# A change to a kernel

A Trainium2 kernel in raw Bass. Each change is traced through the code before it is run; then its result is given, and at the end why.

## The inputs

From the reference program:

~~~python
D_MODEL = 1024
BATCH = 1
SEQ = 1024
DEPTH = 2
GRID_W = 64
CTX_LEN = 256
HEAD_DIM = 64
GROUP_HEADS = 4
GROUP_WIDTH = GROUP_HEADS * HEAD_DIM
N_MIXERS = 4
MIX_WIDTH = N_MIXERS * GROUP_WIDTH
KV_HEADS = 2
KV_GROUPS = GROUP_HEADS // KV_HEADS
KV_WIDTH = KV_HEADS * HEAD_DIM
GDN_CONV = 3
GDN_CHUNK = 64
HGRN_CHUNK = 16
Q_BLOCK = 128
WINDOW = 128
ROPE_THETA = 10000.0
D_FF = 2816
FFN_CONV = 3
N_MOD = 6
EPS = 1e-6
NEG = -1e30
F32 = jnp.float32
IN_SIZES = (
    3 * GROUP_WIDTH,
    GROUP_WIDTH,
    2 * GROUP_HEADS,
    2 * GROUP_HEADS,
    GROUP_WIDTH,
    2 * KV_WIDTH,
    GROUP_WIDTH,
    2 * KV_WIDTH,
    GROUP_WIDTH,
    2 * GROUP_WIDTH,
    GROUP_WIDTH,
    GROUP_WIDTH,
)
IN_WIDTH = sum(IN_SIZES)
kernel_name = 'hybrid_parallel_heads_dit_block'
_drawn_inputs = setup_inputs
def setup_inputs(seed: int = 0) -> dict:
    key = jax.random.key(seed)
    ks = jax.random.split(key, 25)
    def normal(k, shape, scale):
        return jax.random.normal(k, shape, F32) * scale
    def gain(k, shape):
        return 1.0 + 0.05 * jax.random.normal(k, shape, F32)
    dt = jnp.exp(jax.random.uniform(ks[14], (DEPTH, 2, GROUP_HEADS), F32, math.log(1e-3), math.log(1e-1)))
    return {
        'x': normal(ks[0], (BATCH, SEQ, D_MODEL), 1.0),
        'c': normal(ks[1], (BATCH, D_MODEL), 1.0),
        'ctx': normal(ks[2], (BATCH, CTX_LEN, D_MODEL), 1.0),
        'c_ctx': normal(ks[3], (D_MODEL,), 1.0),
        'ada_w': normal(ks[4], (DEPTH, D_MODEL, N_MOD * D_MODEL), D_MODEL ** -0.5),
        'ada_b': normal(ks[5], (DEPTH, N_MOD * D_MODEL), 0.02),
        'norm_pre_mix': gain(ks[6], (DEPTH, D_MODEL)),
        'norm_post_mix': gain(ks[7], (DEPTH, D_MODEL)),
        'norm_pre_ffn': gain(ks[8], (DEPTH, D_MODEL)),
        'norm_post_ffn': gain(ks[9], (DEPTH, D_MODEL)),
        'w_in': normal(ks[10], (DEPTH, D_MODEL, IN_WIDTH), D_MODEL ** -0.5),
        'w_out': normal(ks[11], (DEPTH, MIX_WIDTH, D_MODEL), MIX_WIDTH ** -0.5),
        'gdn_conv_w': normal(ks[12], (DEPTH, GDN_CONV, 3 * GROUP_WIDTH), GDN_CONV ** -0.5),
        'gdn_a_log': jnp.log(jax.random.uniform(ks[13], (DEPTH, 2, GROUP_HEADS), F32, 1.0, 16.0)),
        'gdn_dt_bias': dt + jnp.log(-jnp.expm1(-dt)),
        'gdn_norm': gain(ks[15], (DEPTH, HEAD_DIM)),
        'attn_q_norm': gain(ks[16], (DEPTH, HEAD_DIM)),
        'attn_k_norm': gain(ks[17], (DEPTH, HEAD_DIM)),
        'swa_sink': normal(ks[18], (DEPTH, GROUP_HEADS), 0.5),
        'hgrn_lb_raw': normal(ks[19], (DEPTH, 2, GROUP_WIDTH), 0.5),
        'hgrn_norm': gain(ks[20], (DEPTH, HEAD_DIM)),
        'ffn_w_up': normal(ks[21], (DEPTH, D_MODEL, 2 * D_FF), D_MODEL ** -0.5),
        'ffn_conv_w': normal(ks[22], (DEPTH, FFN_CONV, 2 * D_FF), FFN_CONV ** -0.5),
        'ffn_conv_b': normal(ks[23], (DEPTH, 2 * D_FF), 0.02),
        'ffn_w_down': normal(ks[24], (DEPTH, D_FF, D_MODEL), D_FF ** -0.5),
    }
def setup_inputs(seed=0):
    import zlib
    import numpy as np
    out = dict(_drawn_inputs(seed))
    spreads = {}
    factors = {'gdn_norm': 2.953,
     'attn_q_norm': 8.0,
     'attn_k_norm': 8.0,
     'swa_sink': 59.076,
     'hgrn_lb_raw': 7.213,
     'hgrn_norm': 2.904,
     'ffn_conv_b': 4.096}
    for name, (base, spread) in spreads.items():
        noise = np.random.default_rng([zlib.crc32(name.encode()), seed]).standard_normal(out[name].shape)
        drawn = base * np.exp(spread * noise) if base else spread * noise
        out[name] = jnp.asarray(drawn.astype(out[name].dtype))
    for name, factor in factors.items():
        out[name] = (out[name] * factor).astype(out[name].dtype)
    return out
~~~

## The kernel

This version passes the check below. Parts that the changes do not touch are left out, as marked.

~~~python
from contextlib import ExitStack
import numpy as np
import concourse.bass as bass
from concourse import mybir
ALU = mybir.AluOpType
ACT = mybir.ActivationFunctionType
F32 = mybir.dt.float32
U32 = mybir.dt.uint32
AX_X = mybir.AxisListType.X
P = 128
D_MODEL = 1024
SEQ = 1024
CTX = 256
T = SEQ + CTX
DEPTH = 2
HD = 64
H = 4
KD = D_MODEL // P
NT = T // P
# ... lines 20 to 25 left out
LEVELS = 7
T_GDN, T_Z, T_BQ, T_BK, T_BV, T_CQ, T_CK, T_CV, T_HQ, T_HF, T_HI, T_HG, T_BETA = (
    0, 6, 8, 10, 11, 12, 14, 15, 16, 18, 22, 24, 26)
N_IN = 27
# ... lines 30 to 35 left out
V_GCONV = V_POST_FFN + KD
# ... lines 37 to 44 left out
V_LB = V_DTB + 1
V_SINK = V_LB + DEPTH * 4
NV = V_SINK + H
C_IDENT = 0
C_ONES = C_IDENT + P
# ... lines 50 to 59 left out
SEGS = ((0, 512), (512, 512), (1024, 256))
# ... lines 61 to 90 left out
def consume(eng, sem, n=1):
    eng.wait_ge(sem, n)
    eng.sem_inc(sem, -n)
def settle(eng, ins, own):
    ins.then_inc(own, 1)
    consume(eng, own)
def publish(eng, ins, own, *sems):
    settle(eng, ins, own)
    for s in sems:
        eng.sem_inc(s, 1)
class Chip:
# ... lines 102 to 107 left out
    def sb(self, stack, name, shape, dt=F32):
        return stack.enter_context(self.nc.sbuf_tensor(f"{name}_{self.count}", shape, dt))
    def banks(self, stack, name, n):
        return stack.enter_context(self.nc.psum_tensor(f"{name}_{self.count}", [P, n * 512], F32))
    def sem(self, stack, name):
        return stack.enter_context(self.nc.semaphore(f"{name}_{self.count}"))
    def sems(self, stack, name, n):
        return [self.sem(stack, f"{name}{i}") for i in range(n)]
    def const(self, col, n=P):
        return self.consts[:, col:col + n]
    def vec(self, col, n=1):
        return self.vecs[:, col:col + n]
# ... lines 120 to 123 left out
def load_phase(k, a):
    with k.phase() as st:
        loaded, own = k.sem(st, "loaded"), k.sem(st, "own")
        with k.nc.Block() as block:
            @block.sync
            def _(sp):
                sp.dma_start(k.consts[:, :], a["consts"][:, 0:N_MIX]).then_inc(loaded, 16)
# ... lines 131 to 136 left out
def modulation_phase(k, a, layer):
    n_it = N_MOD * D_MODEL // 512
    with k.phase() as st:
        w = k.sb(st, "ada_w", [P, 2, KD, 512])
        ps = [k.banks(st, f"mod_ps{s}", 1) for s in range(2)]
# ... lines 142 to 144 left out
        own = k.sem(st, "own")
        with k.nc.Block() as block:
# ... lines 147 to 165 left out
            def _(dve):
                for s in range(2):
                    dve.sem_inc(w_free[s], 1)
                    dve.sem_inc(ps_free[s], 1)
                consume(dve, vec_in, 16)
                with dve.Fori(0, n_it // 2) as i:
                    for s in range(2):
                        consume(dve, ps_full[s])
                        dve.sem_inc(w_free[s], 1)
                        cols = bass.ds((i * 2 + s) * 4, 4)
# ... lines 176 to 180 left out
                for m, col in ((1, V_PRE_MIX), (4, V_PRE_FFN)):
                    part = k.mods[:, m * KD:(m + 1) * KD, :]
                    settle(dve, dve.tensor_scalar(part, part, 1.0, None, ALU.add), own)
                    settle(dve, dve.tensor_tensor(part, part, widen(k.vec(col, KD), 2), ALU.mult), own)
                for m, col in ((2, V_POST_MIX), (5, V_POST_FFN)):
                    part = k.mods[:, m * KD:(m + 1) * KD, :]
                    settle(dve, dve.tensor_tensor(part, part, widen(k.vec(col, KD), 2), ALU.mult), own)
                lb0, lb1 = k.vec(V_LB, 4), k.vec(V_LB + 4, 4)
# ... lines 189 to 191 left out
                else:
                    settle(dve, dve.tensor_tensor(k.lb[:, 0:4], lb1, lb0, ALU.subtract), own)
                for s in range(2):
                    consume(dve, w_free[s])
        own_a, go, back = k.sem(st, "own_a"), k.sem(st, "go"), k.sem(st, "back")
        with k.nc.Block() as block:
            @block.scalar
            def _(act):
# ... lines 200 to 205 stand in the diff
    return [(0, SEQ, 0)] + ([(SEQ, n, 1)] if n > SEQ else [])
def row_factor(k, st, dve, act_sems, ps, r, n, own, width, eps=EPS):
    settle(dve, dve.tensor_scalar(r[:, 0:n], ps[:, 0:n], 1.0 / width, eps, ALU.mult, ALU.add), own)
    publish(dve, dve.reciprocal(r[:, 0:n], r[:, 0:n]), own, act_sems)
def norm_phase(k, n, m_shift, m_scale, spill=None):
    with k.phase() as st:
        sq = k.sb(st, "sq", [P, 2, T])
        acc = k.sb(st, "acc", [P, T])
        r = k.sb(st, "r", [P, T])
        ps = k.banks(st, "ps", 3)
        sq_full, sq_free = k.sems(st, "sq_full", 2), k.sems(st, "sq_free", 2)
        acc_pe, sum_dve, inv_act, root_dve = (k.sem(st, s) for s in ("acc_pe", "sum_dve", "inv_act", "root_dve"))
        scaled = k.sem(st, "scaled")
        own_a, own_v, spilled = k.sem(st, "own_a"), k.sem(st, "own_v"), k.sem(st, "spilled")
        with k.nc.Block() as block:
            @block.scalar
            def _(act):
# ... lines 223 to 228 left out
                for t in range(KD):
                    consume(act, scaled)
                    for lo, hi, s in token_parts(n):
                        last = act.activation(k.hT[:, t, lo:hi], k.hT[:, t, lo:hi], ACT.Identity,
                                              bias=k.mods[:, m_shift * KD + t, s:s + 1])
                settle(act, last, own_a)
            @block.vector
            def _(dve):
                for t in range(KD):
                    consume(dve, sq_full[t % 2])
                    if t == 0:
                        ins = dve.tensor_copy(acc[:, 0:n], sq[:, 0, 0:n])
                    else:
                        ins = dve.tensor_tensor(acc[:, 0:n], acc[:, 0:n], sq[:, t % 2, 0:n], ALU.add)
# ... lines 243 to 251 left out
                for t in range(KD):
                    for lo, hi, s in token_parts(n):
                        ins = dve.scalar_tensor_tensor(k.hT[:, t, lo:hi], k.xT[:, t, lo:hi],
                                                       k.mods[:, m_scale * KD + t, s:s + 1], r[:, lo:hi],
                                                       ALU.mult, ALU.mult)
                        if hi < n:
                            ins.then_inc(own_v, 1)
                            consume(dve, own_v)
                    ins.then_inc(scaled, 1)
            @block.tensor
            def _(pe):
# ... lines 263 to 266 left out
                mm.then_inc(sum_dve, 1)
# ... lines 268 to 274 left out
        for lo, width in SEGS:
# ... lines 276 to 279 left out
def input_projection_phase(k, a, layer):
    with k.phase() as st:
        w = k.sb(st, "w_in", [P, 2, KD, P])
        out = k.sb(st, "rows", [P, 2, T])
        ps = [k.banks(st, f"ps{s}", 3) for s in range(2)]
        w_full, w_free = k.sems(st, "w_full", 2), k.sems(st, "w_free", 2)
        ps_full, ps_free = k.sems(st, "ps_full", 2), k.sems(st, "ps_free", 2)
        out_free = k.sems(st, "out_free", 2)
        own = k.sem(st, "own")
# ... lines 289 to 292 left out
        def multiply(pe, s):
            consume(pe, w_full[s], 16)
            consume(pe, ps_free[s])
            products(pe, ps[s], w[:, s], k.hT, KD, T).then_inc(ps_full[s], 1)
        def collect(act, s, tile):
            consume(act, ps_full[s])
            act.sem_inc(w_free[s], 1)
            consume(act, out_free[s], 16)
            publish(act, act.activation(out[:, s, :], ps[s][:, 0:T], ACT.Copy), own, ps_free[s])
            act.dma_start(k.rows[tile], out[:, s, :]).then_inc(out_free[s], 16)
        with k.nc.Block() as block:
# ... lines 304 to 316 left out
            def _(act):
                for s in range(2):
                    act.sem_inc(w_free[s], 1)
                    act.sem_inc(ps_free[s], 1)
                    act.sem_inc(out_free[s], 16)
# ... lines 322 to 329 left out
def matmul_into_phase(k, w_dram, n_k, rhs, dest, n, add):
    with k.phase() as st:
        w = k.sb(st, "w", [P, 2, n_k, P])
        ps = [k.banks(st, f"ps{s}", 3) for s in range(2)]
        w_full, w_free = k.sems(st, "w_full", 2), k.sems(st, "w_free", 2)
        ps_full, ps_free = k.sems(st, "ps_full", 2), k.sems(st, "ps_free", 2)
        own = k.sem(st, "own")
        with k.nc.Block() as block:
# ... lines 338 to 344 left out
            def _(pe):
                with pe.Fori(0, KD // 2) as i:
                    for s in range(2):
                        consume(pe, w_full[s], 16)
                        consume(pe, ps_free[s])
                        products(pe, ps[s], w[:, s], rhs, n_k, n).then_inc(ps_full[s], 1)
            @block.vector
            def _(dve):
                for s in range(2):
                    dve.sem_inc(w_free[s], 1)
                    dve.sem_inc(ps_free[s], 1)
                with dve.Fori(0, KD // 2) as i:
                    for s in range(2):
                        consume(dve, ps_full[s])
                        dve.sem_inc(w_free[s], 1)
                        target = dest[:, i * 2 + s, 0:n]
                        if add:
                            ins = dve.tensor_tensor(target, ps[s][:, 0:n], target, ALU.add)
                        else:
                            ins = dve.tensor_copy(target, ps[s][:, 0:n])
# ... lines 365 to 368 left out
def residual_phase(k, y, n, m_gate, reload=None):
    with k.phase() as st:
# ... lines 371 to 373 left out
        ps = k.banks(st, "ps", 3)
        sq_full, sq_free = k.sems(st, "sq_full", 2), k.sems(st, "sq_free", 2)
        acc_pe, sum_dve, inv_act, root_dve = (k.sem(st, s) for s in ("acc_pe", "sum_dve", "inv_act", "root_dve"))
        own_a, own_v, x_in, scaled = (k.sem(st, s) for s in ("own_a", "own_v", "x_in", "scaled"))
        own_p = k.sem(st, "own_p")
        with k.nc.Block() as block:
# ... lines 380 to 388 left out
            def _(dve):
# ... lines 390 to 404 left out
                for t in range(KD):
# ... lines 406 to 411 left out
                    ins.then_inc(scaled, 1)
# ... lines 413 to 421 left out
            def _(pe):
# ... lines 423 to 426 left out
                mm.then_inc(sum_dve, 1)
# ... lines 428 to 436 left out
        self.width, self.factor, self.rope, self.to_tokens = width, factor, rope, to_tokens
def rows_phase(k, jobs, trig=None):
    with k.phase() as st:
# ... lines 440 to 443 left out
        ps = [k.banks(st, f"ps{s}", 3) for s in range(2)]
        ps_rot = k.banks(st, "ps_rot", 2)
        raw_in, raw_free = k.sems(st, "raw_in", 2), k.sems(st, "raw_free", 2)
        centre_dve, taps_act, y_dve, sq_pe, sum_dve, inv_act, root_dve = (
            k.sem(st, s) for s in ("centre_dve", "taps_act", "y_dve", "sq_pe", "sum_dve", "inv_act", "root_dve"))
# ... lines 449 to 451 left out
        with k.nc.Block() as block:
            @block.sync
            def _(sp):
                for j, job in enumerate(jobs):
                    if j >= 2:
                        consume(sp, raw_free[j % 2])
                    sp.dma_start(raw[:, j % 2, :], k.rows[job.tile]).then_inc(raw_in[j % 2], 16)
            @block.scalar
            def _(act):
                for j, job in enumerate(jobs):
# ... lines 462 to 470 left out
                    act.sem_inc(raw_free[s], 1)
# ... lines 472 to 475 left out
                    elif job.rope or job.to_tokens is not None:
                        act.sem_inc(y_dve, 1)
# ... lines 478 to 480 left out
            def _(dve):
                for j, job in enumerate(jobs):
                    s = j % 2
                    if job.taps is not None:
# ... lines 485 to 492 left out
                        dve.sem_inc(taps_act, 1)
# ... lines 494 to 547 left out
        ps = [k.banks(st, f"ps{s}", 3) for s in range(2)]
        z_in = k.sems(st, "z_in", 2)
        o_act, sq_pe, sum_dve, inv_act, root_dve = (
            k.sem(st, s) for s in ("o_act", "sq_pe", "sum_dve", "inv_act", "root_dve"))
# ... lines 552 to 620 left out
def gdn_phase(k, qkv, bg, both):
    with k.phase() as st:
# ... lines 623 to 634 left out
        S = k.sb(st, "S", [P, 2, H, P])
# ... lines 636 to 647 left out
        sem = {n: k.sems(st, n, 2) for n in names}
        own = {e: k.sem(st, f"own_{e}") for e in ("act", "dve", "pool")}
# ... lines 650 to 654 left out
        after = [k.const(C_STR + (1 - d) * P) for d in range(2)]
# ... lines 656 to 661 left out
        with k.nc.Block() as block:
# ... lines 663 to 692 left out
            def _(dve):
# ... lines 694 to 696 left out
                with dve.Fori(0, NT):
# ... lines 698 to 731 left out
                    for d in range(2):
# ... lines 733 to 740 left out
                        dve.sem_inc(sem["state_pe"][d], 1)
# ... lines 742 to 860 left out
def hgrn_rows_phase(k, q, f, kk, v):
    with k.phase() as st:
# ... lines 863 to 867 left out
        with k.nc.Block() as block:
            @block.sync
            def _(sp):
                for j, t in enumerate(tiles):
                    if j >= 2:
                        consume(sp, raw_free[j % 2])
                    sp.dma_start(raw[:, j % 2, :], k.rows[t]).then_inc(raw_in[j % 2], 16)
                for a in range(2):
                    sp.dma_start(v[:, a, :], k.rows[T_HI + a]).then_inc(direct, 16)
# ... lines 877 to 890 left out
            def _(dve):
                for j in range(4):
# ... lines 893 to 895 left out
                    last = dve.tensor_scalar(f[:, j, :], f[:, j, :], one_less, k.lb[:, j:j + 1], ALU.mult, ALU.add)
                settle(dve, last, own_v)
def hgrn_phase(k, q, f, kk, v, both):
    with k.phase() as st:
# ... lines 900 to 902 left out
        tot = [k.sb(st, f"tot{l}", [P, 2, 2 * (P >> l)]) for l in range(LEVELS + 1)]
        attn = k.sb(st, "attn", [P, 2, H, P])
        krt = k.sb(st, "krt", [P, 2, 2, P])
        vt = k.sb(st, "vt", [P, 2, 2, P])
# ... lines 907 to 910 left out
        sem = {n: k.sems(st, n, 2) for n in names}
        own = {e: k.sem(st, f"own_{e}") for e in ("act", "dve", "pool")}
# ... lines 913 to 915 left out
        with k.nc.Block() as block:
            @block.scalar
            def _(act):
                with act.Fori(0, NT) as i:
                    for d in range(2):
                        col = bass.ds(chunk_of(d, i) * P, P)
# ... lines 922 to 927 left out
                    for d in range(2):
                        consume(act, sem["tr_act"][d])
                        act.activation(krt[:, d], two(B[d][0]), ACT.Copy)
                        publish(act, act.activation(vt[:, d], two(B[d][1]), ACT.Copy), own["act"], sem["tok_pe"][d])
# ... lines 932 to 936 left out
            def _(dve):
                dve.memset(attn[:, :, :, :], 0.0)
                settle(dve, dve.memset(state[:, :, :, :], 0.0), own["dve"])
                for d in range(2):
                    dve.sem_inc(sem["state_pe"][d], 1)
                with dve.Fori(0, NT):
                    for l in range(-1, LEVELS):
                        for d in range(2):
                            mask = ident if l < 0 else k.const(C_LVL + (d * LEVELS + l) * P)
                            consume(dve, sem["lv_dve"][d])
                            dve.sem_inc(sem["read_pool"][d], 1)
                            for p in range(2):
                                ins = dve.copy_predicated(attn[:, d, p::2, :], spread(mask, 2).bitcast(U32),
                                                          two(B[d][2 * ((l + 1) % 2) + p]))
                                settle(dve, ins, own["dve"])
                            dve.sem_inc(sem["free1_pe" if l % 2 == 0 else "free0_pe"][d], 1)
                    for d in range(2):
                        dve.sem_inc(sem["attn_pe"][d], 1)
                    for d in range(2):
# ... lines 956 to 962 left out
                        dve.sem_inc(sem["state_pe"][d], 1)
# ... lines 964 to 966 left out
            def _(pool):
                with pool.Fori(0, NT):
# ... lines 969 to 973 left out
                    for l in range(LEVELS):
                        w = 1 << l
                        for d in range(2):
                            late, early = (1, 0) if d == 0 else (0, 1)
                            blocks = tot[l][:, d, :].rearrange("p (n x) -> p n x", x=2)
# ... lines 979 to 988 left out
            def _(pe):
                with pe.Fori(0, NT):
                    for l in range(-1, LEVELS):
                        for d in range(2):
# ... lines 993 to 998 left out
                            for h in range(H):
                                rows, a = slice(HD * (h % 2), HD * (h % 2 + 1)), h // 2
# ... lines 1001 to 1012 left out
                    for d in range(2):
# ... lines 1014 to 1019 left out
                        for h in range(H):
                            a, p = h // 2, h % 2
                            mm = pe.matmul(B[d][2][HD * p:HD * (p + 1), a * P:(a + 1) * P],
                                           vt[:, d, a, HD * p:HD * (p + 1)], attn[:, d, h, :],
                                           start=False, stop=True, skip_group_check=True)
                        mm.then_inc(sem["o_act"][d], 1)
                        for a in range(2):
                            mm = pe.matmul(B[d][3][:, a * P:(a + 1) * P], krt[:, d, a, :], vt[:, d, a, :],
                                           start=True, stop=True)
                        mm.then_inc(sem["su_dve"][d], 1)
def hgrn_group(k):
    with k.phase() as st:
        both = k.sb(st, "both", [P, 2, 2, T])
        with ExitStack() as inner:
            q, v = k.sb(inner, "q", [P, 2, T]), k.sb(inner, "v", [P, 2, T])
            f, kk = k.sb(inner, "f", [P, 4, T]), k.sb(inner, "kk", [P, 4, T])
# ... lines 1036 to 1208 stand in the diff
        with k.nc.Block() as block:
            @block.sync
            def _(sp):
                sp.dma_start(trig[:, :], a["consts"][:, N_MIX:NC]).then_inc(came, 16)
                consume(sp, came, 16)
def attention_groups(k, a, with_ctx):
    with k.phase() as st:
        table = k.sb(st, "trig", [P, NC - N_MIX])
        band, trig = table[:, 0:3 * P], table[:, 3 * P:]
        trig_phase(k, a, table)
        for window, tq, tk, tv, out in ((False, T_BQ, T_BK, T_BV, 2), (True, T_CQ, T_CK, T_CV, 4)):
            with ExitStack() as inner:
                k.count += 1
                q = k.sb(inner, "q", [P, 2, T])
                kT = k.sb(inner, "kT", [P, T])
                vT = k.sb(inner, "vT", [P, T])
                vt = k.sb(inner, "vt", [P, NT, P])
                jobs = [Job(tq, q[:, 0, :], rope=True), Job(tq + 1, q[:, 1, :], rope=True), Job(tk, kT[:, :], rope=True)]
                if not window:
                    for job, col in zip(jobs, (V_QNORM, V_QNORM, V_KNORM)):
# ... lines 1229 to 1235 stand in the diff
        y = k.sb(st, "y", [P, 2, T])
        ps = [k.banks(st, f"ps{s}", 3) for s in range(2)]
        w_full, w_free = k.sems(st, "w_full", 2), k.sems(st, "w_free", 2)
        ps_act, ps_free = k.sems(st, "ps_act", 2), k.sems(st, "ps_free", 2)
        centre_dve, taps_act, gate_pool, y_free = (k.sems(st, s, 2) for s in ("centre_dve", "taps_act", "gate_pool", "y_free"))
        own = {e: k.sem(st, f"own_{e}") for e in ("act", "dve", "pool")}
        parts = conv_parts(n)
        with k.nc.Block() as block:
            @block.sync
            def _(sp):
                with sp.Fori(0, KH) as i:
# ... lines 1247 to 1250 left out
            def _(pe):
                with pe.Fori(0, KH) as i:
                    for s in range(2):
                        consume(pe, w_full[s], 16)
                        consume(pe, ps_free[s])
                        products(pe, ps[s], w[:, s], k.hT, KD, n).then_inc(ps_act[s], 1)
            @block.scalar
            def _(act):
                for s in range(2):
                    act.sem_inc(w_free[s], 1)
                with act.Fori(0, KH) as i:
                    for s in range(2):
                        tile = s * KF + half * KH + i
                        consume(act, ps_act[s])
                        act.sem_inc(w_free[s], 1)
# ... lines 1266 to 1268 left out
                        publish(act, act.activation(y[:, s, 0:n], ps[s][:, 0:n], ACT.Identity,
                                                    scale=k.taps[:, s, 1:2], bias=k.taps[:, s, 3:4]),
# ... lines 1271 to 1276 left out
            def _(dve):
                for s in range(2):
                    dve.sem_inc(ps_free[s], 1)
                with dve.Fori(0, KH) as i:
                    for s in range(2):
# ... lines 1282 to 1289 left out
                        dve.sem_inc(ps_free[s], 1)
                        dve.sem_inc(taps_act[0] if s == 0 else gate_pool[1], 1)
# ... lines 1292 to 1294 left out
            def _(pool):
                for s in range(2):
                    pool.sem_inc(y_free[s], 1)
# ... lines 1298 to 1304 left out
def ffn(k, a, layer, n):
    with k.phase() as st:
        f = k.sb(st, "f", [P, KD, T])
        with ExitStack() as inner:
            g = k.sb(inner, "g", [P, KH, T])
            for half in range(2):
                ffn_up_phase(k, a, layer, half, g, n)
                matmul_into_phase(k, a["w_down"][layer, half], KH, g, f, n, add=half == 1)
        residual_phase(k, f, n, 5)
def store_phase(k, a):
    with k.phase() as st:
        done = k.sem(st, "done")
        with k.nc.Block() as block:
            @block.sync
            def _(sp):
                sp.dma_start(a["out"], k.xT[:, :, 0:SEQ]).then_inc(done, 16)
                consume(sp, done, 16)
def build(nc, a):
    k = Chip(nc)
    with ExitStack() as st:
        k.rows = nc.dram_tensor("rows", (N_IN, P, T), F32).ap()
        k.consts = k.sb(st, "consts", [P, N_MIX])
        k.vecs = k.sb(st, "vecs", [P, NV])
        k.mods = k.sb(st, "mods", [P, N_MOD * KD, 2])
# ... lines 1329 to 1334 stand in the diff
        load_phase(k, a)
        for layer in range(DEPTH):
            with_ctx = layer < DEPTH - 1
            n = T if with_ctx else SEQ
            modulation_phase(k, a, layer)
            norm_phase(k, T, 0, 1)
            input_projection_phase(k, a, layer)
            gdn_group(k)
            attention_groups(k, a, with_ctx)
            hgrn_group(k)
            with ExitStack() as inner:
                k.count += 1
                y = k.sb(inner, "mixed", [P, KD, T])
                matmul_into_phase(k, a["w_out"][layer], KD, k.hT, y, n, add=False)
# ... lines 1349 to 1352 left out
def layouts(x, c, ctx, c_ctx, ada_w, ada_b, norm_pre_mix, norm_post_mix, norm_pre_ffn, norm_post_ffn,
            w_in, w_out, gdn_conv_w, gdn_a_log, gdn_dt_bias, gdn_norm, attn_q_norm, attn_k_norm,
            swa_sink, hgrn_lb_raw, hgrn_norm, ffn_w_up, ffn_conv_w, ffn_conv_b, ffn_w_down):
    def cols(v):
# ... lines 1357 to 1363 left out
    w_in, vecs, ins = np.asarray(w_in), [], []
    for l in range(DEPTH):
# ... lines 1366 to 1370 left out
        last = np.zeros((D_MODEL, P), w.dtype)
        last[:, BETA_ROW:BETA_ROW + 8] = beta
        last[:, G_ROW:G_ROW + 8] = a
        ins.append(tiles(np.concatenate([qkv_z, rest, last], 1), KD))
        v = np.zeros((P, NV), np.float32)
        v[:, V_ADAB:V_ADAB + 48] = cols(ada_b[l])
        for col, vec in ((V_PRE_MIX, norm_pre_mix), (V_POST_MIX, norm_post_mix), (V_PRE_FFN, norm_pre_ffn),
                         (V_POST_FFN, norm_post_ffn)):
            v[:, col:col + KD] = cols(vec[l])
        v[:, V_GCONV:V_GCONV + 18] = cols(gdn_conv_w[l])
        v[:, V_FCONV:V_FCONV + 6 * KF] = cols(ffn_conv_w[l])
        v[:, V_FBIAS:V_FBIAS + 2 * KF] = cols(ffn_conv_b[l])
        for col, vec in ((V_GNORM, gdn_norm), (V_QNORM, attn_q_norm), (V_KNORM, attn_k_norm), (V_HNORM, hgrn_norm)):
            v[:HD, col] = vec[l]
            v[HD:, col] = vec[l]
# ... lines 1386 to 1392 stand in the diff
    out["w_up"] = np.stack([tiles(w, KD) for w in np.asarray(ffn_w_up)])
    out["w_down"] = np.stack([np.stack([tiles(w[h * KH * P:(h + 1) * KH * P], KH) for h in range(2)])
                              for w in np.asarray(ffn_w_down)])
    out["consts"] = constants()
    return {n: np.ascontiguousarray(v) for n, v in out.items()}
def kernel(**inputs):
    import concourse.bacc as bacc
    from concourse.bass_utils import run_bass_kernel_spmd
    nc = bacc.Bacc("TRN2", target_bir_lowering=False, num_devices=1)
    arrays = {f"in_{n}_dram": v for n, v in layouts(**inputs).items()}
    aps = {n[3:-5]: nc.dram_tensor(n, v.shape, mybir.dt.from_np(v.dtype), kind="ExternalInput").ap()
           for n, v in arrays.items()}
    aps["out"] = nc.dram_tensor("out_0_dram", (P, KD, SEQ), F32, kind="ExternalOutput").ap()
# ... lines 1406 to 1409 left out
~~~

## The check

Each version is built for the chip and then run in the instruction-level simulator with its race detector on. The run must end, and the outputs must be finite and agree with the reference within bounds. A version can fail by a data race, a semaphore race, a deadlock, NaN or inf, wrong values, a read of memory that it has not written, or a refusal by the build. The simulator fills memory that was never written with NaN and refuses most reads of bytes that still belong to an earlier tile. The race detector takes semaphore waits and drains, with what follows from them, as order. Queue order serves between TensorE's matmuls and transposes, except in the row-tile case below; on another engine it does not order a compute instruction's write after an earlier compute instruction's read, whatever the distance. It also counts as data races, when nothing orders them, two engines on one PSUM bank and 32-partition quadrant, reads included; two matmuls from different row tiles of one tiling mode into one bank and quadrant; and two Pool instructions in which different Q7 cores both read or both write the same 16 partitions, the cores being counted from each operand's start partition. A wait on an engine's compute instruction covers its earlier compute instructions. Most reads of SBUF or PSUM bytes last written under another tensor's name are refused, padding included.

## Change 1, to the kernel above

~~~diff
--- before.py
+++ after.py
@@ -200,6 +200,7 @@
                 if layer:
                     act.activation(k.lb[:, 4:8], k.lb[:, 0:4], ACT.Sigmoid, scale=-1.0)
                     settle(act, act.activation(k.lb[:, 0:4], k.lb[:, 0:4], ACT.Sigmoid), own_a)
+                act.activation(k.sink[:, :], k.vec(V_SINK, H), ACT.Copy, scale=float(HD ** 0.5))
                 settle(act, act.activation(k.expa[:, :], k.vec(V_ALOG), ACT.Exp), own_a)
                 settle(act, act.activation(k.expa[:, :], k.expa[:, :], ACT.Copy, scale=-1.0), own_a)
 def token_parts(n):
@@ -1036,173 +1037,213 @@
             hgrn_rows_phase(k, q, f, kk, v)
             hgrn_phase(k, q, f, kk, v, both)
         gate_phase(k, both, 6, T_HG, V_HNORM)
-def attention_phase(k, q, kT, vt, oT_tile, window, band, with_ctx):
+def attention_phase(k, q, kT, vt, oT_tile, window, band, sink, with_ctx):
     with k.phase() as st:
         qs = k.sb(st, "qs", [P, 2, P])
-        near = k.sb(st, "near", [P, 3 * P])
+        near = k.sb(st, "near", [P, 2, 3 * P])
         prob = k.sb(st, "prob", [P, 2, T])
         probT = k.sb(st, "probT", [P, 2, NT, P])
         otok = k.sb(st, "otok", [P, 2 * P])
         mx = k.sb(st, "mx", [P, 2, 2])
         tot = k.sb(st, "tot", [P, 2, 2])
         ps = [k.banks(st, f"score{s}", 3) for s in range(2)]
-        pt = [k.banks(st, f"turn{s}", 1) for s in range(2)]
-        q_pe, q_act = k.sem(st, "q_pe"), k.sem(st, "q_act")
-        names = "score_dve mx_act prob_pe sum_dve turn_full turn_free turned_pe out_dve score_free".split()
+        turned_ps = k.banks(st, "turned", 1)
+        out_ps = k.banks(st, "out", 1)
+        q_pe = k.sem(st, "q_pe")
+        names = "score_dve mx_act prob_pe sum_dve turn_full turn_free".split()
         sem = {n: k.sems(st, n, 2) for n in names}
-        otok_pe = k.sem(st, "otok_pe")
+        out_dve, out_free, otok_pe, turn_out, out_taken = (
+            k.sem(st, n) for n in ("out_dve", "out_free", "otok_pe", "turn_out", "out_taken"))
         own = {e: k.sem(st, f"own_{e}") for e in ("act", "dve")}
         scale = HD ** -0.5
-        order = ((0, 0), (0, 1), (1, 0), (1, 1))
-        def keys_of(chunk, kind):
-            if kind == "ctx":
-                return [(0, kT[:, SEQ:T])]
-            if not window:
-                return [(lo, kT[:, lo:lo + w]) for lo, w in SEGS]
-            return [(256, kT[:, SEQ:T]), (512, near[:, 0:(3 if kind == "middle" else 2) * P])]
+        def width(kind):
+            return {"ctx": CTX, "all": T, "first": CTX + 2 * P, "last": CTX + 2 * P, "middle": CTX + 3 * P}[kind]
+        def score_parts(x, g, parity, kind):
+            rows = slice(HD * g, HD * (g + 1))
+            query = qs[rows, x, :]
+            if kind == "all":
+                return [(lo, query, kT[rows, lo:lo + w]) for lo, w in SEGS]
+            parts = [(256, query, kT[rows, SEQ:T])]
+            if kind != "ctx":
+                parts.append((512, query, near[rows, parity, 0:width(kind) - CTX]))
+            if window:
+                parts.append((256 + width(kind), k.consts[rows, C_ONES:C_ONES + P], sink[rows, 2 * g + x:2 * g + x + 1]))
+            return parts
         def span(kind):
-            lo = 256 if window and kind != "ctx" else 0
-            n = {"ctx": CTX, "all": T, "first": CTX + 2 * P, "last": CTX + 2 * P, "middle": CTX + 3 * P}[kind]
-            return lo, n
+            lo = 0 if kind == "all" else 256
+            return lo, lo + width(kind) + (1 if window else 0)
         def key_chunk(chunk, kind, j):
-            if kind == "ctx":
-                return SEQ // P + j
-            if not window:
+            if kind == "all":
                 return j
             if j < CTX // P:
                 return SEQ // P + j
             return chunk + j - CTX // P - (0 if kind == "first" else 1)
         def batches(kind):
-            n = span(kind)[1] // P
-            return [(c, min(4, n - c), (c // 4) % 2) for c in range(0, n, 4)]
-        def tensor_step(pe, chunk, kind):
+            n = width(kind) // P
+            size = 4 if n > 5 else (n + 1) // 2 if n > 2 else n
+            return [(c, min(size, n - c), i % 2) for i, c in enumerate(range(0, n, size))]
+        def columns(chunk):
+            return bass.ds(chunk * P, P)
+        def score_product(pe, part, g, last):
+            col, stationary, moving = part
+            mm = pe.matmul(ps[g][:, col:col + moving.shape[1]], stationary, moving, start=True, stop=True)
+            if last:
+                mm.then_inc(sem["score_dve"][g], 1)
+        def tensor_first(pe, chunk, parity, kind):
             consume(pe, q_pe)
-            def scores(x, g):
-                consume(pe, sem["score_free"][g])
-                rows = slice(HD * g, HD * (g + 1))
-                for col, keys in keys_of(chunk, kind):
-                    mm = pe.matmul(ps[g][:, col:col + keys.shape[1]], qs[rows, x, :], keys[rows, :],
-                                   start=True, stop=True)
-                mm.then_inc(sem["score_dve"][g], 1)
-            def values(x, g):
+            for g in range(2):
+                parts = score_parts(0, g, parity, kind)
+                for i, part in enumerate(parts):
+                    score_product(pe, part, g, i == len(parts) - 1)
+        def tensor_out(pe):
+            consume(pe, otok_pe)
+            for a in range(2):
+                mm = pe.transpose(turned_ps[:, a * P:(a + 1) * P], otok[:, a * P:(a + 1) * P], k.const(C_IDENT))
+            mm.then_inc(turn_out, 1)
+            consume(pe, out_taken)
+        def tensor_step(pe, prev, cur, nxt):
+            chunk, parity, kind = cur
+            for h in range(4):
+                x, g = h // 2, h % 2
+                if h < 2:
+                    parts = score_parts(1, g, parity, kind)
+                else:
+                    parts = score_parts(0, g, nxt[1], nxt[2]) if nxt else []
+                if h % 2 == 0 and parts:
+                    consume(pe, q_pe)
                 consume(pe, sem["prob_pe"][g])
-                for c, n, b in batches(kind):
-                    consume(pe, sem["turn_free"][b])
+                turns = batches(kind)
+                done = 0
+                for i, (c, n, b) in enumerate(turns):
                     for j in range(c, c + n):
-                        mm = pe.transpose(pt[b][:, (j - c) * P:(j - c + 1) * P], prob[:, g, j * P:(j + 1) * P],
+                        mm = pe.transpose(turned_ps[:, (j - c) * P:(j - c + 1) * P], prob[:, g, j * P:(j + 1) * P],
                                           k.const(C_IDENT))
                     mm.then_inc(sem["turn_full"][b], 1)
-                for c, n, b in batches(kind):
-                    consume(pe, sem["turned_pe"][b])
-                    for j in range(c, c + n):
-                        mm = pe.matmul(ps[g][:, 0:HD], probT[:, g, j, :],
-                                       vt[:, key_chunk(chunk, kind, j), HD * g:HD * (g + 1)],
-                                       start=(j == 0), stop=(c + n == span(kind)[1] // P and j == c + n - 1))
-                mm.then_inc(sem["out_dve"][g], 1)
-            for x in range(2):
-                scores(x, 0)
-                scores(x, 1)
-                values(x, 0)
-                values(x, 1)
-            consume(pe, otok_pe)
-            consume(pe, sem["turn_free"][0])
-            for a in range(2):
-                mm = pe.transpose(pt[0][:, a * P:(a + 1) * P], otok[:, a * P:(a + 1) * P], k.const(C_IDENT))
-            mm.then_inc(sem["turn_full"][0], 1)
+                    if done < len(parts):
+                        score_product(pe, parts[done], g, done == len(parts) - 1)
+                        done += 1
+                    consume(pe, sem["turn_free"][b])
+                if h == 0 and prev is not None:
+                    tensor_out(pe)
+                while done < len(parts):
+                    score_product(pe, parts[done], g, done == len(parts) - 1)
+                    done += 1
+                consume(pe, out_free)
+                for j in range(width(kind) // P):
+                    mm = pe.matmul(out_ps[:, 0:HD], probT[:, g, j, :],
+                                   vt[:, key_chunk(chunk, kind, j), HD * g:HD * (g + 1)],
+                                   start=(j == 0), stop=(j == width(kind) // P - 1))
+                mm.then_inc(out_dve, 1)
+        def exponentials(act, g, kind):
+            lo, hi = span(kind)
+            consume(act, sem["mx_act"][g])
+            publish(act, act.activation(prob[:, g, 0:hi - lo], ps[g][:, lo:hi], ACT.Exp, bias=mx[:, g, 1:2],
+                                        scale=scale, accum_out=tot[:, g, 0:1]), own["act"],
+                    sem["prob_pe"][g], sem["sum_dve"][g])
+        def copy_near(act, cur):
+            chunk, parity, kind = cur
+            if window and kind != "ctx":
+                start = (chunk if kind == "first" else chunk - 1) * P
+                w = width(kind) - CTX
+                act.activation(near[:, parity, 0:w], kT[:, bass.ds(start, w)], ACT.Copy)
+        def scalar_first(act, cur):
+            copy_near(act, cur)
+            act.activation(qs[:, 1, :], q[:, 1, columns(cur[0])], ACT.Copy)
+            publish(act, act.activation(qs[:, 0, :], q[:, 0, columns(cur[0])], ACT.Copy), own["act"], q_pe, q_pe)
+            for g in range(2):
+                exponentials(act, g, cur[2])
+        def scalar_out(act, prev):
+            consume(act, turn_out)
+            publish(act, act.activation(k.hT[:, oT_tile:oT_tile + 2, columns(prev[0])],
+                                        turned_ps[:, 0:2 * P].rearrange("p (a f) -> p a f", f=P), ACT.Copy),
+                    own["act"], out_taken)
         def turn(eng, g, b, kind, copy, name):
             for c, n, bb in batches(kind):
                 if bb == b:
                     consume(eng, sem["turn_full"][b])
-                    publish(eng, copy(probT[:, g, c:c + n, :], pt[b][:, 0:n * P].rearrange("p (c f) -> p c f", f=P)),
-                            own[name], sem["turn_free"][b], sem["turned_pe"][b])
-        def scalar_step(act, chunk, kind):
-            consume(act, q_act)
-            if window and kind != "ctx":
-                n_near = (3 if kind == "middle" else 2) * P
-                start = (chunk if kind == "first" else chunk - 1) * P
-                act.activation(near[:, 0:n_near], kT[:, bass.ds(start, n_near)], ACT.Copy)
-            publish(act, act.activation(qs[:, :, :], q[:, :, bass.ds(chunk * P, P)] if not isinstance(chunk, int)
-                                        else q[:, :, chunk * P:(chunk + 1) * P], ACT.Copy), own["act"], q_pe)
-            lo, n = span(kind)
-            for x in range(2):
-                for g in range(2):
-                    consume(act, sem["mx_act"][g])
-                    if window:
-                        settle(act, act.activation(tot[:, g, 1:2], k.vec(V_SINK + 2 * g + x), ACT.Exp,
-                                                   bias=mx[:, g, 1:2]), own["act"])
-                    publish(act, act.activation(prob[:, g, 0:n], ps[g][:, lo:lo + n], ACT.Exp, bias=mx[:, g, 1:2],
-                                                scale=scale, accum_out=tot[:, g, 0:1]), own["act"],
-                            sem["prob_pe"][g], sem["sum_dve"][g])
-                for g in range(2):
-                    turn(act, g, 0, kind, lambda o, s: act.activation(o, s, ACT.Copy), "act")
-            consume(act, sem["turn_full"][0])
-            cols = bass.ds(chunk * P, P) if not isinstance(chunk, int) else slice(chunk * P, (chunk + 1) * P)
-            publish(act, act.activation(k.hT[:, oT_tile:oT_tile + 2, cols],
-                                        pt[0][:, 0:2 * P].rearrange("p (a f) -> p a f", f=P), ACT.Copy), own["act"],
-                    sem["turn_free"][0])
-        def vector_step(dve, chunk, kind):
-            lo, n = span(kind)
-            for x in range(2):
-                for g in range(2):
-                    consume(dve, sem["score_dve"][g])
-                    if window and kind != "ctx":
-                        blocks = {"first": [(512 + P, 2)], "last": [(512, 0)], "middle": [(512, 0), (512 + 2 * P, 2)]}
-                        for col, m in blocks[kind]:
-                            part = ps[g][:, col:col + P]
-                            settle(dve, dve.tensor_tensor(part, part, band[:, m * P:(m + 1) * P], ALU.add), own["dve"])
-                    settle(dve, dve.reduce_max(mx[:, g, 0:1], ps[g][:, lo:lo + n], AX_X), own["dve"])
-                    if window:
-                        settle(dve, dve.tensor_scalar(mx[:, g, 0:1], mx[:, g, 0:1], scale, k.vec(V_SINK + 2 * g + x),
-                                                      ALU.mult, ALU.max), own["dve"])
-                        ins = dve.tensor_scalar(mx[:, g, 1:2], mx[:, g, 0:1], -1.0, None, ALU.mult)
-                    else:
-                        ins = dve.tensor_scalar(mx[:, g, 1:2], mx[:, g, 0:1], -scale, None, ALU.mult)
-                    publish(dve, ins, own["dve"], sem["mx_act"][g])
-                for g in range(2):
-                    turn(dve, g, 1, kind, dve.tensor_copy, "dve")
-                    h = 2 * g + x
-                    consume(dve, sem["sum_dve"][g])
-                    if window:
-                        settle(dve, dve.tensor_tensor(tot[:, g, 0:1], tot[:, g, 0:1], tot[:, g, 1:2], ALU.add),
-                               own["dve"])
-                    settle(dve, dve.reciprocal(tot[:, g, 0:1], tot[:, g, 0:1]), own["dve"])
-                    consume(dve, sem["out_dve"][g])
-                    publish(dve, dve.tensor_scalar(otok[:, h * HD:(h + 1) * HD], ps[g][:, 0:HD], tot[:, g, 0:1], None,
-                                                   ALU.mult), own["dve"], sem["score_free"][g])
+                    publish(eng, copy(probT[:, g, c:c + n, :],
+                                      turned_ps[:, 0:n * P].rearrange("p (c f) -> p c f", f=P)),
+                            own[name], sem["turn_free"][b])
+        def scalar_step(act, prev, cur, nxt):
+            for h in range(4):
+                g = h % 2
+                turn(act, g, 0, cur[2], lambda o, s: act.activation(o, s, ACT.Copy), "act")
+                if h == 0 and prev is not None:
+                    scalar_out(act, prev)
+                if h == 0 and nxt:
+                    copy_near(act, nxt)
+                if h < 2:
+                    exponentials(act, g, cur[2])
+                elif nxt:
+                    exponentials(act, g, nxt[2])
+                if h % 2 and nxt:
+                    publish(act, act.activation(qs[:, h // 2, :], q[:, h // 2, columns(nxt[0])], ACT.Copy),
+                            own["act"], q_pe)
+        def maximum(dve, g, kind):
+            lo, hi = span(kind)
+            consume(dve, sem["score_dve"][g])
+            for col, m in {"first": [(512 + P, 2)], "last": [(512, 0)],
+                           "middle": [(512, 0), (512 + 2 * P, 2)]}.get(kind, []):
+                part = ps[g][:, col:col + P]
+                settle(dve, dve.tensor_tensor(part, part, band[:, m * P:(m + 1) * P], ALU.add), own["dve"])
+            settle(dve, dve.reduce_max(mx[:, g, 0:1], ps[g][:, lo:hi], AX_X), own["dve"])
+            publish(dve, dve.tensor_scalar(mx[:, g, 1:2], mx[:, g, 0:1], -scale, None, ALU.mult), own["dve"],
+                    sem["mx_act"][g])
+        def vector_first(dve, cur):
+            for g in range(2):
+                maximum(dve, g, cur[2])
+        def vector_step(dve, prev, cur, nxt):
+            for h in range(4):
+                x, g = h // 2, h % 2
+                head = 2 * g + x
+                turn(dve, g, 1, cur[2], dve.tensor_copy, "dve")
+                if h < 2:
+                    maximum(dve, g, cur[2])
+                elif nxt:
+                    maximum(dve, g, nxt[2])
+                consume(dve, sem["sum_dve"][g])
+                settle(dve, dve.reciprocal(tot[:, g, 1:2], tot[:, g, 0:1]), own["dve"])
+                consume(dve, out_dve)
+                publish(dve, dve.tensor_scalar(otok[:, head * HD:(head + 1) * HD], out_ps[:, 0:HD], tot[:, g, 1:2],
+                                               None, ALU.mult), own["dve"], out_free)
             dve.sem_inc(otok_pe, 1)
-            dve.sem_inc(q_act, 1)
-        def schedule(eng, step):
+        last_latent = SEQ // P - 1
+        tail = [(c, 0, "ctx") for c in range(SEQ // P, NT)] if with_ctx else []
+        def chunks(eng, step):
             if window:
-                step(eng, 0, "first")
-                with eng.Fori(1, SEQ // P - 1) as i:
-                    step(eng, i, "middle")
-                step(eng, SEQ // P - 1, "last")
+                step(eng, None, (0, 0, "first"), (1, 1, "middle"))
+                with eng.Fori(0, 2) as i:
+                    for u in range(2):
+                        step(eng, (2 * i + u, u, ""), (2 * i + u + 1, 1 - u, "middle"), (2 * i + u + 2, u, "middle"))
+                step(eng, (4, 0, ""), (5, 1, "middle"), (6, 0, "middle"))
+                step(eng, (5, 1, ""), (6, 0, "middle"), (7, 1, "last"))
+                step(eng, (6, 0, ""), (7, 1, "last"), tail[0] if tail else None)
             else:
-                with eng.Fori(0, SEQ // P) as i:
-                    step(eng, i, "all")
-            if with_ctx:
-                for c in range(SEQ // P, NT):
-                    step(eng, c, "ctx")
+                step(eng, None, (0, 0, "all"), (1, 0, "all"))
+                with eng.Fori(1, last_latent) as i:
+                    step(eng, (i - 1, 0, ""), (i, 0, "all"), (i + 1, 0, "all"))
+                step(eng, (last_latent - 1, 0, ""), (last_latent, 0, "all"), tail[0] if tail else None)
+            for n, cur in enumerate(tail):
+                step(eng, (cur[0] - 1, 0, ""), cur, tail[n + 1] if n + 1 < len(tail) else None)
+        first = (0, 0, "first" if window else "all")
+        final = (tail[-1] if tail else (last_latent, 0, ""))
         with k.nc.Block() as block:
             @block.tensor
             def _(pe):
-                schedule(pe, tensor_step)
+                tensor_first(pe, *first)
+                chunks(pe, tensor_step)
+                tensor_out(pe)
             @block.scalar
             def _(act):
-                act.sem_inc(sem["turn_free"][0], 1)
-                schedule(act, scalar_step)
-                consume(act, q_act)
-                consume(act, sem["turn_free"][0])
+                scalar_first(act, first)
+                chunks(act, scalar_step)
+                scalar_out(act, final)
             @block.vector
             def _(dve):
-                dve.sem_inc(q_act, 1)
-                dve.sem_inc(sem["turn_free"][1], 1)
-                for g in range(2):
-                    dve.sem_inc(sem["score_free"][g], 1)
-                schedule(dve, vector_step)
-                for g in range(2):
-                    consume(dve, sem["score_free"][g])
-                consume(dve, sem["turn_free"][1])
+                dve.sem_inc(out_free, 1)
+                vector_first(dve, first)
+                chunks(dve, vector_step)
+                consume(dve, out_free)
 def trig_phase(k, a, trig):
     with k.phase() as st:
         came = k.sem(st, "came")
@@ -1229,7 +1270,7 @@
                         job.width, job.factor = HD, k.vec(col)
                 jobs.append(Job(tv, vT[:, :], to_tokens=vt))
                 rows_phase(k, jobs, trig)
-                attention_phase(k, q, kT, vt, out, window, band, with_ctx)
+                attention_phase(k, q, kT, vt, out, window, band, k.sink, with_ctx)
 def ffn_up_phase(k, a, layer, half, g, n):
     with k.phase() as st:
         w = k.sb(st, "w_up", [P, 2, KD, P])
@@ -1329,6 +1370,7 @@
         k.cact = k.sb(st, "cact", [P, KD, 2])
         k.lb = k.sb(st, "lb", [P, 8])
         k.expa = k.sb(st, "expa", [P, 1])
+        k.sink = k.sb(st, "sink", [P, H])
         k.taps = k.sb(st, "taps", [P, 2, 4])
         k.xT = k.sb(st, "xT", [P, KD, T])
         k.hT = k.sb(st, "hT", [P, KD, T])
@@ -1386,7 +1428,7 @@
         v[G_ROW:G_ROW + 8, V_ALOG] = np.asarray(gdn_a_log[l]).reshape(-1)
         v[G_ROW:G_ROW + 8, V_DTB] = np.asarray(gdn_dt_bias[l]).reshape(-1)
         v[:, V_LB:V_LB + 8] = cols(hgrn_lb_raw)
-        v[:, V_SINK:V_SINK + H] = np.asarray(swa_sink[l])[None, :]
+        v[::HD, V_SINK:V_SINK + H] = np.asarray(swa_sink[l])[None, :]
         vecs.append(v)
     out["w_in"], out["vecs"] = np.stack(ins), np.stack(vecs)
     out["w_out"] = np.stack([tiles(w, KD) for w in np.asarray(w_out)])
~~~

### Trace

1. The hunks, in order.
 - Modulation: an ACT Copy writes `k.sink[:, :]` from `k.vec(V_SINK, H)`, times 8.
 - Attention buffers: `near` gains a parity axis. `turned_ps` and `out_ps` (1 bank each) replace `pt`. `q_act`, `turned_pe` and `score_free` go; `out_free`, `turn_out` and `out_taken` come.
 - Helpers: the sink becomes an extra score column, `span` grows by 1, and batches are resized.
 - PE, ACT and DVE steps are software-pipelined: scores of head h+2 are made during head h. The chunk schedule is split into (prev, cur, nxt).
 - The call passes `k.sink`, `build` allocates it, and `layouts` fills only rows 0 and 64 of the sink columns.

2. Is `k.sink` written before it is read, and is its value right? The Copy is followed on ACT by `settle(act, ... k.expa ...)`, and a wait on that covers it. The attention phase comes many blocks later. The matmul sums 64 rows of ones times a column with one nonzero row, 0 or 64. That gives 8·sink, and `scale=scale` (1/8) in the Exp restores it. The column is `2 * g + x`, the old head index. The rest of the ones constant lies in omitted lines.

3. PSUM: 3+3+1+1 = 8 banks, as before. Score columns for "middle": 256..511, 512..895, sink at 896, inside bank 1. For "first": sink at 768. For "ctx": sink at 512. No matmul crosses a bank. `span` gives 256..897 for middle, so `prob` takes 641 of 1280 columns. Row tiles: g=0 writes only `ps[0]` and g=1 only `ps[1]`, so different 64-row tiles never share a bank. This closes.

4. Schedule by hand, window: cur 0 first; then the loop gives i=0: cur 1 (parity 1), 2 (0); i=1: cur 3 (1), 4 (0), nxt 5 (1); then 5 (1), 6 (0), 7 (1, last). The parities agree between the nxt and cur roles. Non-window: cur 0, loop 1..6, then 7. Tail 8 and 9 when `with_ctx`. The largest near start in the loop is chunk 5: 4·128+384 = 896, in bounds; last: 768+256 = 1024, in bounds.

5. `q_pe`: `scalar_first` raises it twice. PE takes one in `tensor_first` and one at h=0. ACT adds one at h=1 (taken at h=2) and one at h=3 (taken at the next h=0). Both late increments follow ACT's consume of `turn_full` for that h, hence follow the earlier PE takes. With `nxt` None neither side acts. Two raised increments from one engine resemble `scaled` in `norm_phase`, which also runs ahead. Closed.

6. `turned_ps`: can PE overwrite a batch being read? After each batch there is `consume(pe, sem["turn_free"][b])`. Batches: all 4,4,2 (b 0,1,0); middle 3,2; first and last 2,2; ctx 2. The otok transposes end in `consume(pe, out_taken)`. Closed for both readers.

7. `probT[g]` at head h+2 is written after `turn_full`, raised by a PE instruction later than head h's output matmuls. PE reads it only after every `turn_free`. `out_ps` is guarded by `out_free` (1 initially, raised after the DVE scale) and `out_dve`. `otok` is rewritten after `consume(dve, out_dve)` at h=0, which follows `tensor_out` in PE order. All close.

8. Could `prob[g]` be overwritten by the early Exp while PE still transposes? Take all → ctx: the single score part is issued after batch 0, so `score_dve` is early. But ACT first runs its turns for batches 0 and 2, and batch 2 is PE's last. For middle, batch 1 is DVE's turn, which precedes `maximum` and so `mx_act`. Closed.

9. `ps[g]`: PE writes scores of h+2 after `consume(pe, sem["prob_pe"][g])`. That follows the Exp of h, which follows DVE's reductions through `mx_act`. `mx[g]` is rewritten by DVE after `score_dve[g]`, and the same chain puts the Exp's bias read before it. `qs` and `near` are rewritten only after a `turn_full` later than their last PE readers. Closed.

10. `tot[:, g, 0:1]`: who orders its rewrite? ACT writes it by `accum_out=tot[:, g, 0:1]` in `exponentials`, whose only wait is `consume(act, sem["mx_act"][g])`. DVE reads it in `dve.reciprocal(tot[:, g, 1:2], tot[:, g, 0:1])`. The order in `vector_step` for h=0, chunk 0, is:
 - `turn(dve, 0, 1, ...)`;
 - `maximum(dve, 0, ...)`, which works on head h+2 (x=1, same g=0) and raises `mx_act[0]`;
 - `consume(dve, sem["sum_dve"][0])`, met by the first Exp from `scalar_first`;
 - the reciprocal, which should read the first Exp's sum.

 ACT at h=0 does its turn, `copy_near`, then `exponentials(act, 0, ...)`. It passes as soon as `mx_act[0]` is up and writes `tot[:, 0, 0:1]` again.

11. Does any wait put that ACT write after the DVE read? After its turn, ACT at h=0 waits only on `mx_act[0]` (`scalar_out` needs a prev). `mx_act[0]` was raised before the reciprocal was issued. DVE's first signal after the reciprocal is `out_free`, taken by PE. PE has already issued what this Exp needs: the last score part precedes `consume(pe, out_free)`. So no path runs from the reciprocal's read to the Exp's write. The removed code had `score_free[g]` raised after the division, which held the next scores and hence the next Exp; nothing replaces it for `tot`.

12. Does the second column help? `tot[:, g, 1:2]` holds the reciprocal, so the later scale is safe from ACT. The sum itself stays in one column per g. The pair is unordered at every h with a following head on that g, in both the window and the non-window phase. If ACT were fast, the reciprocal would take the wrong sum. Even when timing is kind, the detector counts only waits and drains, with what follows from them, as order for these two instructions.

13. Deadlock check: PE at h=0 with prev waits `otok_pe` (end of DVE's previous step) and `out_taken` (ACT after its turns). ACT's Exp waits on scores that PE issues after `out_taken`. DVE's `maximum` waits on the same scores. DVE's scale waits on `out_dve`, and PE's `out_free` was raised by the previous head. No cycle appears.

14. Space: `near` grows by 1536 B and `sink` by 16 B per partition, and the total cannot be formed from the printed lines. `bass.ds` with an integer start was already used for `near`. No earlier failure is visible.

15. Weighing: the `tot[:, g, 0:1]` write by ACT against the DVE reciprocal read is unordered on every schedule, first met at chunk 0, head 0 of the first attention phase. Wrong values would need ACT's accumulator write to overtake a short DVE instruction and are less likely. The forecast is a data race on `tot`.

Verdict before the run: it fails with a data race (chance of passing: 4 in 100).

### Result

The version failed with a data race.

~~~text
RaceCondition: Single-core race (core 0)
READ(tot_14) without proper synchronization with prior op WRITE(tot_14) which is Activation instruction #310, but this READ is only synchronized with Activation instructions through #308.
Prior Instruction I-2813 : ACT Activation out=[dt.float32@prob_14_set:[[2560, 128], [1, 1280]], dt.float32@tot_14_set:[[4, 128], [1, 1]]] in=[dt.float32@score0_14_set:[[1536, 128], [1, 1280]], dt.float32@mx_14_set+1:[[4, 128], [1, 1]], 0.125, 0] func=ActivationFunctionType.Exp  update:S[own_act_14]++1
Current Instruction I-3248 : DVE Reciprocal out=[dt.float32@tot_14_set+1:[[4, 128], [1, 1]]] in=[dt.float32@tot_14_set:[[4, 128], [1, 1]]]  update:S[own_dve_14]++1
~~~

## Trying a fix

Steps 10 and 11 found it. The 1280-wide Exp on `score0_14` is ACT write #310 of `tot_14`; the DVE Reciprocal reads that column while covered only through #308. The reciprocal must precede `mx_act`, so it moves ahead of `maximum`, needing no new buffer.

~~~diff
--- before.py
+++ after.py
@@ -1198,10 +1198,10 @@
                 head = 2 * g + x
                 turn(dve, g, 1, cur[2], dve.tensor_copy, "dve")
+                consume(dve, sem["sum_dve"][g])
+                settle(dve, dve.reciprocal(tot[:, g, 1:2], tot[:, g, 0:1]), own["dve"])
                 if h < 2:
                     maximum(dve, g, cur[2])
                 elif nxt:
                     maximum(dve, g, nxt[2])
-                consume(dve, sem["sum_dve"][g])
-                settle(dve, dve.reciprocal(tot[:, g, 1:2], tot[:, g, 0:1]), own["dve"])
                 consume(dve, out_dve)
                 publish(dve, dve.tensor_scalar(otok[:, head * HD:(head + 1) * HD], out_ps[:, 0:HD], tot[:, g, 1:2],
~~~

The reciprocal is settled before `maximum` raises `mx_act[g]`, so the next Exp on that g cannot rewrite the sum early. The moved wait needs only the current head's Exp, released two heads before, so it closes no cycle. Column 1 of `tot` is read by the scale before the next reciprocal. No space is added. The remaining risk is a second fault in the window or context schedule, or in the sink column, that the first stop hid. Chance of passing: 87 in 100.

The patched version passed the check.

The pass shows the check finds no fault left; the patched version was not run on a chip. The patch cures the fault and keeps the pipelining; it gives up only starting `maximum` before the current head's sum is divided. "The reciprocal must precede `mx_act`" is too strong: a sum column per x would serve too. "released two heads before" is untrue of chunk 0's first two heads, which `vector_first` releases.

## Why change 1 failed

The code decides it by one rule: the last read of a buffer must be ordered before another engine's write to it. `exponentials` itself waits only for `mx_act[g]`, which DVE raised before it read the sum, and ACT's waits before that do not cover the read either. Before the change, `score_free[g]`, raised after the division, held back the next scores. A chip is exposed too: the Trainium skill's architecture page calls unsynced concurrent access by parallel engines a real hazard. The chip case was not run.

The trace in hindsight. Steps 10 and 11 decided it. Step 13 is false as a general statement: in the `"all"` phase three score parts go out with three batches, so PE issues the last score before `tensor_out` and its `out_taken` wait. Only kinds with more parts than batches, such as `"middle"`, leave a score for after it. Its finding of no cycle does not depend on this. Step 15 rated an overtaking ACT write as less likely; the message lists the Exp's write as the prior op, so that rating has no support, though the forecast did not rest on it.

Step 2 left the ones constant to omitted lines, and step 14 formed no space total. The patched version keeps the sink column, the buffers and the chunk schedule, so its pass settles those doubts for the check, together with the closures in steps 3 to 9 and the absence of a deadlock in step 13. Step 12's claim about the window phase and every later head follows from the code but was not shown by the failing run, which stopped at one pair.

To carry over. When a kernel is pipelined so that the next head's maximum is published early, list every buffer the released Exp writes, its `accum_out` included, and check that the last reader of each is ordered before the Exp, through that signal or through another wait the engine has already passed, as ACT's own turns do for `prob` in step 8. When a semaphore such as `score_free` is removed, check what else it ordered besides the scores.
